# A change to a kernel

A Trainium2 kernel in raw Bass. Each change is traced through the code before it is run; then its result is given, and at the end why.

## The inputs

From the reference program:

~~~python
D_MODEL = 1024
BATCH = 1
SEQ = 1024
DEPTH = 1
DEC_BATCH = 8
DEC_SEQ = 4
PAST_LEN = 8192
PAGE_SIZE = 128
H_A = 4
HD_A = 128
D_A = H_A * HD_A
CONV_W = 4
GDN_CHUNK = 64
H_B = 4
DH_B = 64
D_B = H_B * DH_B
SGU_CHUNK = 128
H_C = 4
N_C = 64
D_C = H_C * N_C
RANK_W = 64
RANK_A = 64
RANK_G = 128
D_MIX = D_A + D_B + D_C
AB_SPLITS = (D_A, D_A, D_A, D_A, H_A, H_A, D_B, D_B)
C_SPLITS = (D_C, D_C, D_C, RANK_W, RANK_A, RANK_G)
C_OFF = sum(AB_SPLITS)
N_C_IN = sum(C_SPLITS)
N_IN = C_OFF + N_C_IN
N_GROUPS = 4
EXPERTS_PER_GROUP = 4
N_EXPERTS = N_GROUPS * EXPERTS_PER_GROUP
TOP_K_IN_GROUP = 2
D_FF_E = 512
NORM_EPS = 1e-6
LN_EPS = 1e-5
GN_EPS = 64e-5
kernel_name = "hymba_style_gdn_sgu_rwkv7_hmoe_step"
~~~

The reference program's inputs, by name, type and shape:

~~~text
x_prompt: float32 [1, 1024, 1024]
x_sample: float32 [8, 4, 1024]
state_gdn: float32 [1, 8, 4, 128, 128]
state_gdn_conv: float32 [1, 8, 3, 1536]
state_rwkv: float32 [1, 8, 4, 64, 64]
state_rwkv_shift: float32 [1, 8, 1024]
norm_mix: float32 [1, 1024]
norm_ffn: float32 [1, 1024]
norm_final: float32 [1024]
w_in: float32 [1, 1024, 3592]
gdn_conv_w: float32 [1, 4, 1536]
gdn_a_log: float32 [1, 4]
gdn_dt_bias: float32 [1, 4]
gdn_norm_w: float32 [1, 128]
sgu_ln_w: float32 [1, 256]
sgu_ln_b: float32 [1, 256]
sgu_w: float32 [1, 4, 128, 128]
sgu_b: float32 [1, 4, 128]
rwkv_mu: float32 [1, 1024]
rwkv_w0: float32 [1, 256]
rwkv_w_up: float32 [1, 64, 256]
rwkv_a0: float32 [1, 256]
rwkv_a_up: float32 [1, 64, 256]
rwkv_g_up: float32 [1, 128, 256]
rwkv_k_k: float32 [1, 256]
rwkv_k_a: float32 [1, 256]
rwkv_r_k: float32 [1, 4, 64]
rwkv_ln_w: float32 [1, 256]
rwkv_ln_b: float32 [1, 256]
w_out: float32 [1, 1024, 1024]
router_group_w: float32 [1, 1024, 4]
router_group_b: float32 [1, 4]
router_expert_w: float32 [1, 1024, 16]
router_expert_b: float32 [1, 16]
expert_w_gate: float32 [1, 16, 1024, 512]
expert_w_up: float32 [1, 16, 1024, 512]
expert_w_down: float32 [1, 16, 512, 1024]
~~~

## The kernel

This version passes the check below. Parts that the changes do not touch are left out, as marked.

~~~python
from contextlib import ExitStack
import math
import numpy as np
import concourse.bass as bass
from concourse import mybir
ds = bass.ds
F32 = mybir.dt.float32
U32 = mybir.dt.uint32
I32 = mybir.dt.int32
ALU = mybir.AluOpType
ACT = mybir.ActivationFunctionType
AX_X = mybir.AxisListType.X
P = 128
D = 1024
KD = D // P
SEQ = 1024
NT = SEQ // P
NB, TB = 8, 4
NS = NB * TB
NTOK = SEQ + NS
NEXT = NTOK + NB
TILES = NT + 1
CH = 352
H = 4
# ... lines 25 to 43 left out
NROWS = _at
# ... lines 45 to 53 left out
ROWS_SLOT, SLOTS, RING = 32, 96, 4
RESIDUAL_AT, ROUTE_SIZE = 2496, 448
SPARE = ROWS_SLOT * RING
ROUNDS = (SLOTS + 1) // RING + 1
TABLE = ROUNDS * RING + RING
ROUND = 1.5 * 2.0 ** 23
NE, NG, EPG, FF = 16, 4, 4, 512
# ... lines 61 to 67 left out
    def sb(self, name, *shape, dt=F32):
        return self.stack.enter_context(self.nc.sbuf_tensor(name, list(shape), dt))
def bc(ap, axis, n):
    u = ap.unsqueeze(axis)
    shape = list(u.shape)
    shape[axis] = n
    return u.to_broadcast(shape)
# ... lines 75 to 86 left out
BLOCKS = [slice(32 * b, 32 * b + 32) for b in range(4)]
def make_masks(pool, m, s):
# ... lines 89 to 94 left out
    def sel(view, pattern, base, chm, op=ALU.is_ge, fill=0.0):
# ... lines 96 to 129 left out
def build(nc, A, O, debug=None):
    with ExitStack() as root:
# ... lines 132 to 135 left out
        ps = root.enter_context(nc.psum_tensor("ps", [P, 8, 512], F32))
        C = Ctx(nc, root)
        m = Names()
        m.ident, m.ones, m.causal, m.blk64 = (C.sb(n, P, P) for n in ("ident", "ones", "causal", "blk64"))
        m.rw, m.lev = C.sb("rw_mask", P, 2, P), C.sb("lev_mask", P, 2, P)
        m.id32, m.after32 = C.sb("ident_blocks", P, 32), C.sb("minus_after_blocks", P, 32)
        m.causal4, m.rw4, m.blk4, m.seq4 = C.sb("causal4", NS, NS), C.sb("rw4_mask", NS, 2, NS), C.sb("blk4", NS, NS), C.sb("seq4", NS, NB)
        m.reset4 = C.sb("reset4", P, NS)
        vecs = C.sb("vecs", P, NROWS)
        m.omka = C.sb("one_minus_ka", P, 2)
# ... lines 146 to 153 left out
        Q = Ctx(nc, persist)
# ... lines 155 to 160 left out
        def vec(name, i=0, n=1):
            a = ROWS[name][0] + i
            return vecs[:, a:a + n]
        pre = [Q.sb(f"pre_{u}", P, 3 + SEQ + NB * (3 + TB)) for u in range(2)]
        kk = [pre[c][:, 0:NTOK] for c in range(2)]
        def place(name, off, *shape):
# ... lines 167 to 170 left out
        LATE = 14592
# ... lines 172 to 177 left out
        hT = place("hT", 4032, P, KD, NEXT)
        wbuf = [place(f"w_in_{u}", 12544 + 1024 * u, P, KD, P) for u in range(2)]
        wg = place("w_gate_cols", LATE, P, KD, 32)
        cst = place("conv_state_T", LATE + 256, P, 12, NB * 3)
# ... lines 182 to 207 left out
        at = {b: n for n, b in enumerate(order)}
# ... lines 209 to 245 left out
        early = sems("pre_", "zz z s w x0 out final".split())
        prompt_sems = Names(**{n: nc.alloc_semaphore(name="tp_" + n) for n in PROMPT_SEMS})
        prompt = prompt_stage(place, LATE, x_first, nc, A, O, prompt_sems, s, at["z3"] + 1, early, ps, m, g, gc_rows, near_inv)
        with nc.Block() as block:
            @block.sync
            def _(sp):
# ... lines 252 to 277 left out
                for dst, src in (
# ... lines 279 to 285 left out
                    sp.dma_start(dst, src).then_inc(s.small, 16)
# ... lines 287 to 370 left out
            def _(pe):
                def scaled_tile(i):
                    n, b = rows(i), 4 + 2 * (i % 2)
                    pe.wait_ge(s.dg, i + 1)
                    if i >= 2:
                        pe.wait_ge(s.hT, i - 1)
                    for k in range(KD):
                        last = pe.matmul(ps[:, b + k // 4, (k % 4) * P:(k % 4) * P + n], x[i][0:n, k * P:k * P + P], dg[i % 2][0:n, 0:n],
                                         start=True, stop=True)
                    last.then_inc(s.xT, 1)
# ... lines 381 to 436 left out
                scaled_tile(0)
                pe.wait_ge(s.rows, 16)
                pe.transpose(ps[:, 3, 0:KD], rowtab[0:KD], m.ident[0:KD, 0:KD]).then_inc(s.setupT, 1)
                for i in range(1, 4):
                    scaled_tile(i)
                begin("v0")
                pe.wait_ge(s.hT, 3)
                chunk("v0", 0)
                for i in range(4, 7):
# ... lines 446 to 453 stand in the diff
                for b in range(12):
                    pe.transpose(ps[:, 3, 24 * b:24 * b + 24], cs_in[:, b * P:b * P + P], m.ident[0:24, 0:24])
# ... lines 456 to 461 stand in the diff
                columns("v1")
# ... lines 463 to 480 left out
                def gate_columns():
                    pe.wait_ge(s.small, 16 * 11)
                    pe.wait_ge(s.vout, 3)
                    for k in range(KD):
                        for c in range(4):
                            pe.matmul(ps[NS * c:NS * c + NS, 6, 0:256], wg[:, k, :], hT[:, k, 256 * c:256 * c + 256], start=(k == 0), stop=(k == KD - 1))
# ... lines 487 to 494 left out
                def log_decay_sums():
# ... lines 496 to 500 left out
                    pe.matmul(ps[:, 6, 448:480], m.ones[0:NS, :], gsel[:].rearrange("p b h -> p (b h)"), start=True, stop=True).then_inc(s.gate_pe, 1)
# ... lines 502 to 521 left out
                def part(n, *cs):
                    def parts():
                        if n == 0 and cs[0] == 0:
                            pe.wait_ge(s.gate_act, GATE_ACT["rows"])
                        if n == 3 and cs[0] == 0:
                            pe.wait_ge(s.near_read, 1)
                        for c in cs:
                            norm_chunk(n, c)
                    return parts
                def near_grams_a():
                    pe.wait_ge(s.nrm_done, 4)
                    pe.wait_ge(s.nrm_ln, 3 * 3)
                    for t in range(NT):
                        for h in range(H):
                            n = ((t % 4) * H + h) * 32
                            for b, r in enumerate(BLOCKS):
# ... lines 538 to 540 left out
                def near_grams_c(e):
                    def go():
# ... lines 543 to 545 left out
                        for h in range(H):
                            q, n = slice(64 * (h % 2), 64 * (h % 2) + 64), (2 * e + h // 2) * 32
                            for r in BLOCKS:
# ... lines 549 to 555 stand in the diff
                         ("c4", 2): [near_grams_c(4), near_grams_c(5)], ("c5", 0): [near_grams_c(6), near_grams_c(7)]}
                block("c2")
                block("c3")
# ... lines 559 to 590 left out
            def _(act):
# ... lines 592 to 601 left out
                def out(b, dst, f, bias=0.0):
                    act.wait_ge(s.pj, at[b] + 1)
                    act.activation(dst.rearrange("p (a n) -> p a n", n=CH), pbank(b)[:, :, 0:CH], f, bias=bias).then_inc(s.ev, 1)
                def out_conv(j):
                    b, u = f"q{j}", j % 2
                    act.wait_ge(s.pj, at[b] + 1)
                    if j == 0:
                        act.wait_ge(s.vec, 1)
# ... lines 610 to 638 left out
                def norm_logs(n, *cs):
                    dst = acc[n] if n < 2 else rs
                    if n == 3:
                        act.wait_ge(s.nrm_done, 9)
                    for c in cs:
                        act.wait_ge(s.nrm, 3 * n + c + 1)
                        act.activation(dst[:, c * CH:c * CH + CH], ps[:, 6 + (n + c) % 2, 0:CH], ACT.Ln, bias=L2_EPS).then_inc(s.nrm_ln, 1)
                def norm_exp(n):
                    dst = acc[n] if n < 2 else rs
                    act.drain()
                    act.activation(dst, dst, ACT.Exp, scale=-0.5).then_inc(s.rs, 1)
# ... lines 650 to 696 left out
                act.drain()
                act.wait_ge(s.decay, 1)
# ... lines 699 to 707 stand in the diff
                act.wait_ge(s.pj, at["tails"] + 1)
                act.activation(tails_rows.rearrange("p (a n) -> p a n", n=512), pbank("tails")[0:27], ACT.Copy).then_inc(s.ev, 1)
                norm_logs(2, 0, 1, 2)
# ... lines 711 to 713 left out
                norm_logs(3, 0, 1, 2)
# ... lines 715 to 721 left out
                for j in range(2):
                    out(f"l{j}", lw[:, j, :], ACT.Sigmoid, vec("rwkv_w0", j))
                for j in range(2):
                    out(f"l{2 + j}", bb[:, j, :], ACT.Sigmoid, vec("rwkv_a0", j))
# ... lines 726 to 750 left out
            def _(dve):
                for u in range(2):
                    dve.memset(pre[u][:, 0:3], 0.0)
                dve.memset(st4[:], 1.0)
                dve.drain()
                dve.sem_inc(s.vec, 1)
# ... lines 757 to 762 left out
                def channels(i):
                    n, b = rows(i), 4 + 2 * (i % 2)
                    dve.wait_ge(s.xT, i + 1)
                    dve.tensor_tensor(hT[:, :, tokens(i):tokens(i) + n], ps[:, b:b + 2, :].rearrange("p a (k n) -> p (a k) n", n=P)[:, :, 0:n],
                                      bc(vec("norm_mix", 0, KD), 2, n), ALU.mult).then_inc(s.hT, 1)
                dve.wait_ge(s.ident, 1)
                diagonal(0)
                dve.wait_ge(s.setupT, 1)
                dve.tensor_copy(vecs[:, 0:KD], ps[:, 3, 0:KD]).then_inc(s.vec, 1)
                dve.drain()
                for i in range(TILES):
# ... lines 774 to 787 stand in the diff
                def last_tokens(half):
                    dve.wait_ge(s.shT, half + 1)
# ... lines 790 to 796 left out
                def centre(i):
                    t0, k, n = batches[i]
                    src = ps[0:n, 6:8, :].rearrange("p a (h d) -> p (a h) d", d=HC)[:, 0:k * H, :]
                    mu, var, c3, s3 = stat(i, 0), stat(i, 1), of_batch(i, vc), of_batch(i, sqv)
# ... lines 801 to 805 left out
                    dve.tensor_tensor(c3, src, bc(mu, 2, HC), ALU.subtract).then_inc(s.vc, 1)
                    dve.drain()
                    dve.tensor_tensor(s3, c3, c3, ALU.mult)
                    dve.drain()
                    dve.tensor_reduce(var, s3, AX_X, ALU.add).then_inc(s.var, 1)
                def scale(i):
                    t0, k, n = batches[i]
                    c3 = of_batch(i, vc)
                    c2 = vc[0:n, t0:t0 + k].rearrange("p t h d -> p t (h d)")
# ... lines 815 to 819 left out
                    dve.tensor_tensor(c2, c2, bc(lnwb[0:n, 1, :], 1, k), ALU.add).then_inc(s.vn, 1)
                def gate(i):
# ... lines 822 to 824 left out
                    for c in range(2):
                        o = tmp.rearrange("p t h d -> p (t h d)")[:, c * 512:c * 512 + k * n]
                        src = ps[:, 6:8, :].rearrange("p a (j c n) -> p (a j) c n", j=2, c=2)[:, 0:k, c, 0:n]
                        dst = ub[:, c, tokens(t0):tokens(t0) + k * n]
# ... lines 829 to 869 left out
                def removal_key(c):
                    dve.drain()
                    dve.tensor_scalar(kk[c], cb[:, 2 + c, :], vec("rwkv_k_k", c), None, ALU.mult).then_inc(s.kr, 1)
# ... lines 873 to 908 left out
                def near_a():
# ... lines 910 to 917 left out
                    dve.tensor_tensor(LcA[:], LcA[:], bc(m.id32[:], 1, NT * H), ALU.add).then_inc(s.near_rows, 1)
                def near_c():
# ... lines 920 to 924 left out
                    dve.tensor_tensor(LcC[:], LcC[:], bc(m.id32[:], 1, NT * H), ALU.add).then_inc(s.near_rows, 1)
# ... lines 926 to 989 left out
                for c in range(2):
                    dve.scalar_tensor_tensor(kc_part, bb[:, c, :], vec("rwkv_k_a", c), cb[:, 2 + c, :], ALU.mult, ALU.mult)
                    dve.drain()
                    dve.scalar_tensor_tensor(cb[:, 2 + c, :], cb[:, 2 + c, :], m.omka[:, c:c + 1], kc_part, ALU.mult, ALU.add).then_inc(s.kc, 1)
# ... lines 994 to 1026 left out
        nc.clear_and_free_semaphores(list(prompt_sems.values()) + list(s.values()))
        nc.all_engine_barrier()
# ... lines 1029 to 1035 stand in the diff
        moe_sems = sems("e_", MOE_SEMS)
        output_stage(nc, A, O, sems("o_", TAIL_SEMS), early, moe_sems, ps, m, g, x_first, route, h2_rows, sum_rows, gc_sample)
        experts(nc, A, O, moe_sems, sems("f_", FIN_SEMS), ps, m, g, route, h2_rows, sum_rows)
# ... lines 1039 to 1043 left out
def prompt_stage(place, late, x_first, nc, A, O, s, pr, z3, early, ps, m, g, gc_rows, near_inv):
    at_end = [0]
    def sb(name, *shape):
        at_end[0] += math.prod(shape[1:]) + 7 & ~7
        return place("p_" + name, at_end[0] - (math.prod(shape[1:]) + 7 & ~7), *shape)
# ... lines 1049 to 1055 left out
    S, XA, vnew = sb("S", P, H, P), sb("XA", P, H, P), sb("vnew", P, H, P)
# ... lines 1057 to 1069 left out
    gq, at, KR = [gq0, gq1], [at0, at1], [KR0, KR1]
# ... lines 1071 to 1077 left out
    two = lambda a: a.rearrange("p (c n) -> p c n", c=2)
# ... lines 1079 to 1083 left out
    def pool_tiles(pool):
# ... lines 1085 to 1126 left out
        for t in range(-1, NT):
# ... lines 1128 to 1148 left out
            if t >= 0:
                pool.tensor_tensor(rk[:], g.cb[:, 0:2, cols(t)], g.cb[:, 2:4, cols(t)], ALU.mult)
                pool.drain()
                pool.tensor_tensor(rk[:], rk[:], bc(g.vec("rwkv_r_k", 0, 2), 2, P), ALU.mult).then_inc(s.bon, 1)
# ... lines 1153 to 1172 left out
    def pe_tiles(pe, columns_z3):
# ... lines 1174 to 1179 left out
        for t in range(-1, NT):
# ... lines 1181 to 1291 left out
            def norm_sum():
                pe.wait_ge(s.sqo, now)
                pe.wait_ge(s.Sup, now)
                pe.matmul(ps[:, 4, :], m.ones[:], flat(sq[:]), start=True, stop=True).then_inc(s.osum, 1)
# ... lines 1296 to 1505 left out
    def dve_tiles(dve):
# ... lines 1507 to 1520 left out
        for t in range(-1, NT):
# ... lines 1522 to 1566 left out
            def gated():
                dve.wait_ge(s.sqo, now)
                dve.scalar_tensor_tensor(g.zg[:, :, cols(t)], bank(6), g.vec("gdn_norm_w"), g.zg[:, :, cols(t)], ALU.mult, ALU.mult).then_inc(s.og, 1)
# ... lines 1570 to 1617 left out
    def sp_tiles(sp):
# ... lines 1619 to 1641 left out
        sp.dma_start(x_first[:], A["x_prompt"][0, 0:P]).then_inc(early.x0, 16)
# ... lines 1643 to 1662 left out
    S = [g.qkv[:, 8 + h, 0:SEQ].rearrange("p (b v) -> p b v", b=NB) for h in range(H)]
# ... lines 1664 to 1671 left out
def output_stage(nc, A, O, s, pre, moe_sems, ps, m, g, x_first, route, h2_rows, sum_rows, gc_sample):
    wo = g.qkv[:, 0:KD, 0:D]
    S, zin, Z = sample_views(g)
# ... lines 1675 to 1685 left out
    with ExitStack() as st:
        T = Ctx(nc, st)
        kbm, pairs_of = T.sb("s_k_windows", P, H, 36 * NB), T.sb("pairs_of_choices", P, 2 * TILES, ROWS_SLOT)
        wr = T.sb("w_router", P, KD, 32)
        T.sb("up_to_residual", P, RESIDUAL_AT - ROUTE_SIZE - H * 36 * NB - 2 * TILES * ROWS_SLOT - KD * 32)
        xy = T.sb("residual", P, NT, D)
        T.sb("under_residual_first", P, D)
        ssq = T.sb("ffn_ssq", P, TILES, 2)
        part = T.sb("logit_parts", P, P)
# ... lines 1695 to 1699 left out
        place = T.sb("r_place", P, 2, TILES, NG + NE)
        before_t = T.sb("r_chosen_before", P, TILES - 1, NE)
        valid = route.valid
        strict = T.sb("strictly_before", P, P)
        iota = T.sb("iota_row", P, P)
        sel = T.sb("choice_onehot", P, 2, TILES, NE)
        sel2 = T.sb("choice_product", P, 2, TILES, NE)
        sels = T.sb("chosen", P, TILES, NE)
        rank = T.sb("rank", P, TILES, NE)
# ... lines 1709 to 1716 left out
        Aid = g.ub[:].rearrange("p a n -> p (a n)")[:, 2 * TILES * ROWS_SLOT:6 * TILES * ROWS_SLOT].rearrange("p (a n) -> p a n", n=2 * ROWS_SLOT)
        den = T.sb("r_choice_den", P, TILES)
        Arow, Bcol = row_choice_views(g)
# ... lines 1720 to 1724 left out
        kdec, Xs, vnew, on, sj = (wide(a) for a in range(5))
# ... lines 1726 to 1729 left out
        LB, at, atq, gct = (g.cb[:, 2, 896 + a * NS:928 + a * NS] for a in range(4))
# ... lines 1731 to 1737 left out
        q = [slice(NS * h, NS * h + NS) for h in range(H)]
        r = [slice(64 * (h % 2), 64 * (h % 2) + 64) for h in range(H)]
# ... lines 1740 to 1744 left out
            return ps[:, (4 if i == LAST else 2) + a, :].rearrange("p (k n) -> p k n", n=P)
        logit_bank = lambda i: 7 if i == LAST else 2
# ... lines 1747 to 1753 stand in the diff
            @block.sync
            def _(sp):
                sp.dma_start(gch, gc_sample.partition_broadcast(P)).then_inc(s.gql, 16)
                for h in range(H):
                    sp.dma_start(gct[q[h], :], gc_sample[h, :].partition_broadcast(NS)).then_inc(s.gql, 16)
                sp.dma_start(xy[:, 1, :], A["x_prompt"][0, P:2 * P]).then_inc(s.x0, 16)
                sp.dma_start(wr[:, :, 0:NG], A["router_group_w"][0].rearrange("(k p) c -> p k c", p=P)).then_inc(s.wr, 16)
                sp.dma_start(wr[:, :, NG:NG + NE], A["router_expert_w"][0].rearrange("(k p) c -> p k c", p=P)).then_inc(s.wr, 16)
                sp.dma_start(rb[:, 0:NG], A["router_group_b"][0].partition_broadcast(P)).then_inc(s.wr, 16)
                sp.dma_start(rb[:, NG:NG + NE], A["router_expert_b"][0].partition_broadcast(P)).then_inc(s.wr, 16)
                sp.wait_ge(pre.final, 16 * 3)
# ... lines 1765 to 1770 left out
                for i in range(6):
                    out_rows(i)
                    if i == 0:
                        sp.wait_ge(s.zeros, 1)
                        for spare_of in (h2_rows, sum_rows):
                            sp.dma_start(spare_of[NTOK:NTOK + SPARE, :].rearrange("(r p) d -> p r d", p=ROWS_SLOT),
# ... lines 1777 to 1794 left out
                sp.wait_ge(s.xo, 16 * (TILES + 2))
            @block.gpsimd
# ... lines 1797 to 1803 stand in the diff
                pool.tensor_tensor(ax[:], ac[:], g.lw[:, :, sm], ALU.subtract).then_inc(s.aex, 1)
                pool.memset(kbm[:], 0.0)
# ... lines 1806 to 1818 left out
                pool.tensor_tensor(windows(kbm[:]), by_seq(g.qkv[:, 4:8, sm]), by_seq(egn), ALU.mult)
# ... lines 1820 to 1830 left out
                pool.wait_ge(s.zadd, 1)
                for h in range(H):
                    zz = Z[r[h], :, :, h // 2, r[h]]
                    last = pool.tensor_tensor(zz, zz, bc(el[r[h], h // 2, :].rearrange("p (q b) -> p q b", q=2), 3, HC), ALU.mult)
                last.then_inc(s.zdec, 1)
                pool.wait_ge(s.row, 1)
                for c in range(2):
                    of_c = slice(c * TILES, c * TILES + TILES)
                    pool.tensor_tensor(Aid[:, of_c, 0:ROWS_SLOT], Arow[:, of_c], behind[:], ALU.mult).then_inc(s.id, 1)
            @block.tensor
            def _(pe):
                def project(i, half, ks=range(KD)):
                    n = rows(i)
                    if i >= 1 and ks[0] == 0:
                        pe.wait_ge(s.x2, 2 * (i - 1) + half + 1)
                    for k in ks:
                        last = pe.matmul(ps[0:n, half, :], mix[k][:, where(i)], wo[:, k, half * 512:half * 512 + 512], start=(k == 0), stop=(k == KD - 1))
                    if ks[-1] == KD - 1:
                        last.then_inc(s.out, 1)
                def transposes(i, halves=(0, 1)):
# ... lines 1851 to 1853 left out
                    elif i >= 1:
                        pe.wait_ge(s.hT, i)
# ... lines 1856 to 1861 left out
                def router(i, halves=(0, 1)):
# ... lines 1863 to 1865 left out
                    for a in halves:
                        if i == LAST and a == 1:
                            pe.wait_ge(s.hTd, 1)
                        else:
                            pe.wait_ge(s.hT, i + 1)
                        for k in range(4 * a, 4 * a + 4):
                            last = pe.matmul(ps[BLOCKS[k % 4], logit_bank(i), 32:32 + n], wr[:, k, :], h2T[u][:, k, 0:n], start=a == 0, stop=a == 1)
                    if halves[-1] == 1:
                        last.then_inc(s.lp, 1)
                def logits(i):
                    n = rows(i)
                    pe.wait_ge(s.lpc, i + 1)
                    pe.matmul(ps[0:n, logit_bank(i), 0:W], part[:, 0:n], m.id32[:, 0:W], start=True, stop=True).then_inc(s.lg, 1)
                def project_around(i, middle):
                    project(i, 1, range(4))
                    middle()
                    project(i, 1, range(4, KD))
                def both(dst, w, cols, start=False, stop=False):
                    for c in range(2):
                        last = pe.matmul(dst, w, sel[:, c, cols].rearrange("p t e -> p (t e)"), start=start and c == 0, stop=stop and c == 1)
                    return last
                def ranks_first():
# ... lines 1888 to 1905 stand in the diff
                        for j in range(2):
# ... lines 1907 to 1909 left out
                def masks_by_head():
                    pe.wait_ge(s.i4, 1)
                    pe.wait_ge(s.zc, 1)
                    e = i4[0:NS].rearrange("p h n -> p (h n)")
# ... lines 1914 to 1955 left out
                def residuals():
                    pe.wait_ge(s.kqd, 1)
                    pe.wait_ge(pre.s, 16 * H)
# ... lines 1959 to 2023 left out
                def state_out():
                    pe.wait_ge(s.zdec, 1)
                    for b in range(NB):
                        for j in range(2):
                            a = 2 * b + j
# ... lines 2029 to 2037 stand in the diff
                transposes(0)
                level_y()
                project(2, 0)
# ... lines 2041 to 2045 left out
                project(3, 0)
# ... lines 2047 to 2051 left out
                project(4, 0)
# ... lines 2053 to 2056 left out
                project(5, 0)
# ... lines 2058 to 2067 left out
                project(7, 0)
# ... lines 2069 to 2073 left out
                project(8, 0, range(4))
                logits(6)
                project(8, 0, range(4, KD))
                transposes(7)
                project(8, 1, range(4))
                transposes(8, (0,))
                router(7)
                project(8, 1, range(4, KD))
# ... lines 2082 to 2088 left out
                for c in range(2):
                    pe.wait_ge(s.id, c + 1)
# ... lines 2091 to 2101 stand in the diff
                    n, u = rows(i), i % 2
                    act.wait_ge(s.x2, 2 * i + 2)
# ... lines 2104 to 2115 left out
                def parts_out(i):
# ... lines 2117 to 2119 left out
                    act.activation(part[:, 0:n], ps[:, logit_bank(i), 32:32 + n], ACT.Copy).then_inc(s.lpc, 1)
                def to_channels(i):
# ... lines 2122 to 2127 left out
                    last.then_inc(s.hT, 1)
# ... lines 2129 to 2200 left out
                for a, (t0, t1) in enumerate(parts):
                    act.wait_ge(s.exd, a + 1)
                    act.activation(route.exps[:, t0:t1], route.exps[:, t0:t1], ACT.Exp).then_inc(s.ex, 1)
            @block.vector
            def _(dve):
                def residual(i, half):
                    n = rows(i)
                    if i:
                        dve.wait_ge(s.out, 2 * i + half - 1)
                    else:
                        dve.wait_ge(pre.out, half + 1)
                    x = x_tile(i)[:, half * 512:half * 512 + 512]
                    dve.tensor_tensor(x, x, ps[0:n, half, :], ALU.add).then_inc(s.x2, 1)
# ... lines 2214 to 2216 left out
                    dve.wait_ge(s.rs, i + 1)
                    dve.scalar_tensor_tensor(L[0:n, t, :], ps[0:n, logit_bank(i), 0:W], ssq[0:n, i, 0:1], rb[0:n], ALU.mult, ALU.add).then_inc(s.lgd, 1)
# ... lines 2219 to 2224 stand in the diff
                dve.memset(pairs_of[:], 0.0)
                dve.memset(before_t[:, 0], 0.0)
# ... lines 2227 to 2235 left out
                dve.tensor_tensor(strict[:], m.causal[:], m.ident[:], ALU.subtract)
                dve.tensor_tensor_scan(iota[:], m.ones[:], m.ones[:], 0.0, ALU.mult, ALU.add)
# ... lines 2238 to 2240 left out
                dve.tensor_reduce(back[:], strict[:], AX_X, ALU.add)
                dve.drain()
                dve.tensor_scalar(back[:], back[:], -4.0, None, ALU.mult)
                dve.tensor_scalar(spare[:], iota[:, 0:ROWS_SLOT], 4.0, 4.0 * NTOK, ALU.mult, ALU.add)
                dve.tensor_scalar(quad[:], quad[:], 1.0 - 4.0 * ROWS_SLOT, 4.0 * (NTOK + P - 1), ALU.mult, ALU.add)
                dve.drain()
                dve.tensor_scalar(ids[:], ids[:], back[:], None, ALU.add)
                dve.tensor_tensor(quad[:], quad[:], back[:], ALU.add)
                dve.drain()
# ... lines 2250 to 2257 stand in the diff
                dve.wait_ge(s.gql, 16 * (H + 1))
                dve.tensor_scalar(at, gct, GC, 0.0, ALU.subtract, ALU.min).then_inc(s.dtp, 1)
# ... lines 2260 to 2265 left out
                residual(0, 1)
# ... lines 2267 to 2274 left out
                dve.wait_ge(s.x0, 16)
                residual(1, 0)
                dve.wait_ge(s.wr, 16 * 4)
                dve.tensor_tensor(wr[:], wr[:], bc(g.vec("norm_ffn", 0, KD), 2, 32), ALU.mult).then_inc(s.wrn, 1)
                residual(1, 1)
# ... lines 2280 to 2339 left out
                def choose(t0, t1):
                    V = L[:, t0:t1].rearrange("p t (s k) -> p (t s) k", k=EPG)
                    n = (t1 - t0) * (1 + NG)
                    pair = pairs_of[:].rearrange("p a n -> p (a n)")[:, 0:16 * n].rearrange("p (s k) -> p s k", k=16)
                    for d in range(1, EPG):
                        last = 5 * (EPG - 1 - d) + 1
                        dve.tensor_tensor(pair[:, :, d:d + last:5], V[:, :, d:EPG], V[:, :, 0:EPG - d], ALU.is_gt)
                        dve.tensor_tensor(pair[:, :, 4 * d:4 * d + last:5], V[:, :, 0:EPG - d], V[:, :, d:EPG], ALU.is_ge)
                    dve.drain()
                    places = better[:, t0 * (1 + NG):t1 * (1 + NG)]
                    step(dve.tensor_reduce, places, pair.rearrange("p s (i j) -> p s i j", j=EPG), AX_X, ALU.add)
                    of = lambda a, b: better[:, a * (1 + NG):b * (1 + NG)].rearrange("p (t s) k -> p t (s k)", s=1 + NG)
                    dve.tensor_scalar(place[:, 0, t0:min(t1, NT)], of(t0, min(t1, NT)), 0.0, None, ALU.is_equal)
                    if t1 > NT:
                        dve.tensor_scalar(place[:, 0, NT:TILES], of(NT, TILES), 0.0, valid[:], ALU.is_equal, ALU.mult)
                    step(dve.tensor_scalar, place[:, 1, t0:t1], of(t0, t1), 1.0, None, ALU.is_equal)
                    for c in range(2):
                        last = dve.tensor_tensor(by_place(sel[:, c, t0:t1]), bc(place[:, 0, t0:t1, 0:NG], 2, EPG),
                                                 place[:, c, t0:t1, NG:W].rearrange("p t (g e) -> p t e g", e=EPG), ALU.mult)
                    return last
                def exponents(t0, t1):
                    dve.tensor_reduce(gmx[:, t0:t1], L[:, t0:t1, 0:NG], AX_X, ALU.max)
                    for c in range(2):
                        dve.tensor_tensor(by_place(sel2[:, c, t0:t1]), by_place(sel[:, c, t0:t1]), el[:, t0:t1], ALU.mult)
                    dve.drain()
                    dve.tensor_tensor(route.exps[:, t0:t1, 0:NG], L[:, t0:t1, 0:NG], bc(gmx[:, t0:t1], 2, NG), ALU.subtract)
                    step(dve.tensor_reduce, top[:, :, t0:t1], sel2[:, :, t0:t1], AX_X, ALU.add)
                    dve.tensor_tensor(route.exps[:, t0:t1, NG], top[:, 1, t0:t1], top[:, 0, t0:t1], ALU.subtract).then_inc(s.exd, 1)
                residual(7, 1)
                logits(6)
                residual(8, 0)
                dve.drain()
                choose(*parts[0])
                dve.drain()
                step(dve.tensor_tensor, sels[:, 0:NT - 1], sel[:, 0, 0:NT - 1], sel[:, 1, 0:NT - 1], ALU.add)
                for t in range(NT - 1):
                    last = step(dve.tensor_tensor, before_t[:, t + 1], before_t[:, t], sels[:, t], ALU.add)
                last.then_inc(s.chosen, 1)
                logits(7)
                residual(8, 1)
                dve.wait_ge(s.h2p, TILES + 1)
                dve.tensor_copy(h2T[LAST % 2][:, 4:8, 0:rows(LAST)], xT_of(LAST, 1)[:, :, 0:rows(LAST)]).then_inc(s.hTd, 1)
# ... lines 2382 to 2389 stand in the diff
                step(dve.tensor_scalar, ntile[:], totals, 1.0 / ROWS_SLOT, -(ROWS_SLOT + 1.0) / (2 * ROWS_SLOT), ALU.mult, ALU.add)
                step(dve.tensor_scalar, ntile[:], ntile[:], ROUND, None, ALU.add)
                step(dve.tensor_scalar, ntile[:], ntile[:], 1.0 - ROUND, 2.0, ALU.add, ALU.max)
                step(dve.tensor_tensor_scan, incl[:], m.ones[:, 0:NE], ntile[:], 0.0, ALU.mult, ALU.add)
                step(dve.tensor_tensor, first[:], incl[:], ntile[:], ALU.subtract)
                dve.wait_ge(s.ex, 2)
                step(dve.tensor_reduce, den[:], route.exps[:, :, 0:NG], AX_X, ALU.add)
                step(dve.scalar_tensor_tensor, den[:], route.exps[:, :, NG], 1.0, den[:], ALU.add, ALU.mult)
                step(dve.reciprocal, route.w[:, 0], den[:])
                step(dve.tensor_tensor, route.w[:, 1], route.exps[:, :, NG], route.w[:, 0], ALU.mult)
                step(dve.tensor_scalar, route.w[:, :, NT], route.w[:, :, NT], route.valid[:], None, ALU.mult)
                dve.wait_ge(s.rank, 1)
                step(dve.scalar_tensor_tensor, rank[:], bc(first[:], 1, TILES), float(ROWS_SLOT), ranks, ALU.mult, ALU.add)
                step(dve.tensor_tensor, sel2[:], sel[:], bc(rank[:], 1, 2), ALU.mult)
                step(dve.tensor_reduce, rk[:], sel2[:], AX_X, ALU.add)
                step(dve.tensor_scalar, fl[:], rk[:], 1.0 / ROWS_SLOT, -(ROWS_SLOT - 1.0) / (2 * ROWS_SLOT), ALU.mult, ALU.add)
                step(dve.tensor_scalar, fl[:], fl[:], ROUND, None, ALU.add)
                step(dve.tensor_scalar, sk[:], fl[:], -ROUND, None, ALU.add)
                step(dve.scalar_tensor_tensor, fl[:], sk[:], -float(ROWS_SLOT), rk[:], ALU.mult, ALU.add)
                pairs = lambda a: a.rearrange("p c t -> p (c t)")
                dve.tensor_tensor(Arow, bc(iota[:, 0:ROWS_SLOT], 1, 2 * TILES), bc(pairs(fl[:]), 2, ROWS_SLOT), ALU.is_equal).then_inc(s.row, 1)
                dve.wait_ge(s.row, 1)
                for c in range(2):
                    of_c = slice(c * TILES, c * TILES + TILES)
                    dve.tensor_tensor(Aid[:, of_c, ROWS_SLOT:2 * ROWS_SLOT], Arow[:, of_c], bc(route.w[:, c], 2, ROWS_SLOT), ALU.mult).then_inc(s.rw, 1)
                    dve.tensor_tensor(Bcol[:, of_c], bc(iota[:, 0:TABLE], 1, TILES), bc(sk[:, c], 2, TABLE), ALU.is_equal).then_inc(s.slot, 1)
                dve.memset(route.first[:, 0:1], 0)
                dve.tensor_copy(route.first[:, 1:NE + 1], first[:])
                dve.tensor_copy(route.first[:, NE + 1:NE + 2], incl[:, NE - 1:NE])
                dve.tensor_scalar(by_ring[:], ring_at[:], incl[:, NE - 1:NE], 1.0 / RING, ALU.add, ALU.mult)
                step(dve.tensor_scalar, fours[:], incl[:, NE - 1:NE], 1.0 / RING, (2.0 - RING + 1.0) / (2 * RING), ALU.mult, ALU.add)
                dve.tensor_scalar(by_ring[:], by_ring[:], ROUND, None, ALU.add)
                step(dve.tensor_scalar, fours[:], fours[:], ROUND, None, ALU.add)
                dve.tensor_scalar(route.first[:, NE + 4:NE + 4 + RING], by_ring[:], -ROUND, 16.0, ALU.add, ALU.mult)
# ... lines 2424 to 2430 stand in the diff
                dve.wait_ge(s.table, 3)
                dve.tensor_copy(route.weight[:], table_w)
# ... lines 2433 to 2455 left out
def experts(nc, A, O, s, f, ps, m, g, route, h2_rows, sum_rows):
    with ExitStack() as st:
        T = Ctx(nc, st)
# ... lines 2459 to 2482 left out
        with nc.Block() as block:
# ... lines 2484 to 2492 left out
            def _(sp):
# ... lines 2494 to 2511 left out
                sp.wait_ge(s.gu, bound(sp, NE - 2))
# ... lines 2513 to 2517 left out
                for t in range(TILES):
                    sp.wait_ge(f.y, t + 1)
                    dst = O["y_prompt"][0, t * P:t * P + P, :] if t < NT else O["y_sample"].rearrange("b t d -> (b t) d")
                    sp.dma_start(dst, x[t][0:n[t]]).then_inc(f.out, 16)
                sp.wait_ge(f.out, 16 * TILES)
            @block.gpsimd
            def _(pool):
                def gather(r):
                    pool.indirect_dma_start(ring[r][:], None, quarter_rows,
                                            bass.IndirectOffsetOnAxis(ap=idx[:, r:r + 1], axis=0)).then_inc(in_ring[r], 16)
                def next_rows(q, r, loads, copies):
                    pool.wait_ge(in_ring[r], 16 * loads)
                    pool.wait_ge(s.xTp, q + 1)
                    if copies is not None:
                        pool.wait_ge(s.xg, q)
                        pool.wait_ge(s.ix, copies)
                    pool.tensor_copy(idx[:, r:r + 1], route.token[:, ds(q + RING, 1)]).then_inc(s.ix, 1)
                    if copies is not None or r:
                        gather((r + RING - 1) % RING)
                    pool.tensor_copy(xg[:], ring[r][:]).then_inc(s.xg, 1)
                def add_rows(q, r, stored, copies):
# ... lines 2539 to 2541 left out
                    pool.wait_ge(s.ix, copies)
# ... lines 2543 to 2553 stand in the diff
                    next_rows(r + RING, r, 2, RING + 2 * r + 1)
                with pool.Fori(1, m) as i:
                    for r in range(RING):
                        q = RING * i + r
                        add_rows(q, r, i + 1 if r == RING - 1 else i, RING + 2 * q)
                        next_rows(q + RING, r, i + 2, RING + 2 * q + 1)
# ... lines 2560 to 2568 left out
            def _(pe):
# ... lines 2570 to 2581 left out
                def down_before(q, u, loads):
                    pe.wait_ge(in_d[u], 16 * loads)
                    pe.wait_ge(s.hT, q)
# ... lines 2585 to 2608 left out
            def _(act):
# ... lines 2610 to 2616 left out
                def rows_out(q, r, stored=None):
# ... lines 2618 to 2620 left out
                    act.activation(y[r][:], y_bank[:, 0:QD], ACT.Copy, scale=route.weight[:, ds(q, 1)]).then_inc(s.acc, 1)
# ... lines 2622 to 2632 left out
                act.wait_ge(f.ones, 1)
# ... lines 2634 to 2642 left out
            def _(dve):
# ... lines 2644 to 2649 left out
                def channels(q):
                    dve.wait_ge(s.xTp, q + 2)
                    dve.tensor_tensor(xT[:], xr[:], bc(nf, 2, ROWS_SLOT), ALU.mult).then_inc(s.xT, 1)
                def hidden(q, first=False):
# ... lines 2654 to 2658 left out
                    dve.transpose(heT[:], he[:]).then_inc(s.hT, 1)
                dve.memset(ssq[:], 1.0).then_inc(f.ones, 1)
# ... lines 2661 to 2719 left out
~~~

## The check

Each version is built for the chip and then run in the instruction-level simulator with its race detector on. The run must end, and the outputs must be finite and agree with the reference within bounds. A version can fail by a data race, a semaphore race, a deadlock, NaN or inf, wrong values, a read of memory that it has not written, or a refusal by the build. The simulator fills memory that was never written with NaN and refuses most reads of bytes that still belong to an earlier tile. The race detector takes semaphore waits and drains, with what follows from them, as order. Queue order serves between TensorE's matmuls and transposes, except in the row-tile case below; on another engine it does not order a compute instruction's write after an earlier compute instruction's read, whatever the distance. It also counts as data races, when nothing orders them, two engines on one PSUM bank and 32-partition quadrant, reads included; two matmuls from different row tiles of one tiling mode into one bank and quadrant; and two Pool instructions in which different Q7 cores both read or both write the same 16 partitions, the cores being counted from each operand's start partition. A wait on an engine's compute instruction covers its earlier compute instructions. Most reads of SBUF or PSUM bytes last written under another tensor's name are refused, padding included.

## Change 1, to the kernel above

~~~diff
--- before.py
+++ after.py
@@ -446,8 +446,6 @@
                     scaled_tile(i)
                 pe.wait_ge(s.hT, 6)
                 chunk("v0", 1)
-                for i in range(7, TILES):
-                    scaled_tile(i)
                 pe.wait_ge(s.vec, 2)
                 pe.wait_ge(s.cs, 16 * (len(ROWS) + 1))
                 pe.transpose(ps[:, 3, 352:352 + NROWS], rowtab, m.ident[0:NROWS, 0:NROWS])
@@ -456,6 +454,8 @@
                 for k in range(KD):
                     last = pe.transpose(ps[:, 3, 288 + NB * k:288 + NB * k + NB], hp_in[:, k * P:k * P + P], m.ident[0:NB, 0:NB])
                 last.then_inc(s.setupT, 1)
+                for i in range(7, TILES):
+                    scaled_tile(i)
                 pe.wait_ge(s.hT, TILES)
                 pe.wait_ge(s.hT, TILES + 1)
                 chunk("v0", 2).then_inc(s.pj, 1)
@@ -549,7 +549,7 @@
                                 last = pe.matmul(ps[r, 6 + h % 2, n:n + 32], eac[e % 4][q, h // 2, r], eax[e % 4][q, h // 2, r], start=True, stop=True)
                         last.then_inc(s.near_gram, 1)
                     return go
-                steps = {("c2", 0): [part(0, 0, 1)], ("c2", 1): [part(0, 2)], ("c2", 2): [part(1, 0, 1)], ("c3", 0): [part(1, 2)],
+                steps = {("c2", 0): [part(0, 0, 1)], ("c3", 0): [part(0, 2)], ("c3", 1): [part(1, 0, 1)], ("c3", 2): [part(1, 2)],
                          ("c6", 0): [part(2, 0, 1)], ("c6", 1): [part(2, 2)], ("c6", 2): [near_grams_a],
                          ("c7", 1): [part(3, 0, 1)], ("c7", 2): [part(3, 2)],
                          ("c4", 0): [near_grams_c(0), near_grams_c(1)], ("c4", 1): [near_grams_c(2), near_grams_c(3)],
@@ -699,9 +699,8 @@
                 act.activation(decA[:], decA[:], ACT.Exp).then_inc(s.near_exp, 1)
                 norm_logs(0, 0, 1, 2)
                 norm_exp(0)
-                norm_logs(1, 0, 1)
                 out_shift(2)
-                norm_logs(1, 2)
+                norm_logs(1, 0, 1, 2)
                 norm_exp(1)
                 square(0)
                 out_shift(3)
@@ -774,14 +773,15 @@
                     if i + 1 < TILES:
                         diagonal(i + 1)
                     channels(i)
+                    if i == 6:
+                        dve.wait_ge(s.setupT, 2)
+                        dve.tensor_copy(vecs[:, KD:NROWS], ps[:, 3, 352 + KD:352 + NROWS])
+                        dve.drain()
+                        dve.tensor_scalar(m.omka[:], vec("rwkv_k_a", 0, 2), -1.0, 1.0, ALU.mult, ALU.add)
+                        dve.tensor_copy(hT[:, :, NTOK:NEXT], ps[:, 3, 288:288 + KD * NB].rearrange("p (k b) -> p k b", b=NB))
+                        dve.tensor_copy(cst[:].rearrange("p a b -> p (a b)"), ps[:, 3, 0:12 * 24]).then_inc(s.hT, 1)
                 for u in range(2):
                     dve.memset(shift[u][:, 0:1], 0.0)
-                dve.wait_ge(s.setupT, 2)
-                dve.tensor_copy(vecs[:, KD:NROWS], ps[:, 3, 352 + KD:352 + NROWS])
-                dve.drain()
-                dve.tensor_scalar(m.omka[:], vec("rwkv_k_a", 0, 2), -1.0, 1.0, ALU.mult, ALU.add)
-                dve.tensor_copy(hT[:, :, NTOK:NEXT], ps[:, 3, 288:288 + KD * NB].rearrange("p (k b) -> p k b", b=NB))
-                dve.tensor_copy(cst[:].rearrange("p a b -> p (a b)"), ps[:, 3, 0:12 * 24]).then_inc(s.hT, 1)
                 dve.wait_ge(s.masks, 1)
                 dve.wait_ge(s.sgT, 1)
                 dve.tensor_tensor(sguT[:], ps[:, 6, :].rearrange("p (h t) -> p h t", h=H), bc(m.causal[:], 1, H), ALU.mult).then_inc(s.sgTd, 1)
@@ -1029,7 +1029,7 @@
         F = Ctx(nc, root)
         route = Names(w=F.sb("choice_weights", P, 2, TILES), token=F.sb("slot_rows", P, TABLE, dt=U32),
                       idx=F.sb("gather_rows", P, RING, dt=U32), exps=F.sb("choice_exps", P, TILES, NG + 1), valid=F.sb("valid_sample_row", P, 1),
-                      i4=F.sb("ident_by_head", 2 * NS, H, NS),
+                      i4=F.sb("ident_by_head", P, H, NS),
                       weight=F.sb("slot_weights", P, TABLE), first=F.sb("first_slot", P, NE + 4 + RING, dt=U32))
         h2_rows = nc.dram_tensor("h2_rows", [NTOK + SPARE, D], F32, kind="Internal").ap()
         sum_rows = nc.dram_tensor("sum_rows", [NTOK + SPARE, D], F32, kind="Internal").ap()
@@ -1747,7 +1747,7 @@
         parts = ((0, NT - 1), (NT - 1, TILES))
         counts, totals, table, table4 = ps[:, 6, 0:TILES * NE], ps[:, 3, 0:NE], ps[:, 4, 0:TABLE], ps[:, 5, 0:TABLE]
         table_w = ps[:, 7, 128:128 + TABLE]
-        once = place[0:2 * ROWS_SLOT].rearrange("p c t n -> p (c t n)")[:, 0:TABLE]
+        once = place.rearrange("p c t n -> p (c t n)")[:, 0:TABLE]
         i4 = route.i4
         by_group = lambda a: a.rearrange("p h n -> p (h n)")
         with nc.Block() as block:
@@ -1797,7 +1797,8 @@
             def _(pool):
                 pool.tensor_copy(i4[0:NS], bc(m.ident[0:NS, 0:NS], 1, H))
                 pool.tensor_copy(l4[:], bc(m.lev[0:NS, 1, 0:NS], 1, H)).then_inc(s.i4, 1)
-                pool.tensor_copy(i4[NS:2 * NS], bc(m.ident[NS:2 * NS, NS:2 * NS], 1, H))
+                for b in BLOCKS[1:]:
+                    pool.tensor_copy(i4[b], bc(m.id32[b], 1, H))
                 pool.drain()
                 pool.memset(krm[:], 0.0)
                 pool.wait_ge(s.scan, 1)
@@ -1888,18 +1889,17 @@
                     pe.wait_ge(s.chosen, 1)
                     n = (NT - 1) * NE
                     both(counts[:, 0:n], strict[:], slice(0, NT - 1), start=True)
-                    pe.matmul(counts[:, 0:n], m.ones[:], before_t[:, 0:NT - 1].rearrange("p t e -> p (t e)"), start=False, stop=True)
+                    pe.matmul(counts[:, 0:n], m.ones[:], before_t[:, 0:NT - 1].rearrange("p t e -> p (t e)"), start=False, stop=False)
+                    for t in range(NT - 1, TILES):
+                        pe.matmul(counts[:, t * NE:t * NE + NE], m.ones[:], before_t[:, NT - 1], start=False, stop=False)
                 def ranks_last():
                     pe.wait_ge(s.chosen, 2)
                     a, b, c = ((NT - 1 + x) * NE for x in range(3))
                     pe.matmul(totals, m.ones[:], before_t[:, NT - 1], start=True, stop=False)
-                    both(totals, m.ones[:], slice(NT - 1, NT))
-                    both(totals, m.ones[:], slice(NT, TILES), stop=True).then_inc(s.tot, 1)
-                    both(counts[:, a:b], strict[:], slice(NT - 1, NT), start=True)
-                    pe.matmul(counts[:, a:b], m.ones[:], before_t[:, NT - 1], start=False, stop=True)
-                    both(counts[:, b:c], strict[:], slice(NT, TILES), start=True)
-                    pe.matmul(counts[:, b:c], m.ones[:], before_t[:, NT - 1], start=False, stop=False)
-                    both(counts[:, b:c], m.ones[:], slice(NT - 1, NT), stop=True).then_inc(s.rank, 1)
+                    pe.matmul(totals, m.ones[:], sels[:, NT - 1], start=False, stop=False)
+                    pe.matmul(totals, m.ones[:], sels[:, NT], start=False, stop=True).then_inc(s.tot, 1)
+                    pe.matmul(counts[:, b:c], m.ones[:], sels[:, NT - 1], start=False, stop=False)
+                    pe.matmul(counts[:, a:c], strict[:], sels[:, NT - 1:TILES].rearrange("p t e -> p (t e)"), start=False, stop=True).then_inc(s.rank, 1)
                 def state_in():
                     pe.wait_ge(pre.z, 16 * 2 * H)
                     for b in range(NB):
@@ -2029,9 +2029,9 @@
                             last = pe.transpose(ps[:, 4 + a // 4, (a % 4) * P:(a % 4) * P + P], Z[:, b // 4, b % 4, j, :], m.ident[:])
                     last.then_inc(s.zo, 1)
                 state_in()
+                project(1, 0)
                 masks_by_head()
                 grams_a()
-                project(1, 0)
                 grams_c()
                 flip()
                 project(1, 1)
@@ -2091,11 +2091,12 @@
                     pe.wait_ge(s.rw, c + 1)
                     pe.wait_ge(s.slot, c + 1)
                     for a in range(c * TILES, c * TILES + TILES):
-                        last = pe.matmul(table[0:2 * ROWS_SLOT], Aid[:, a, :], Bcol[:, a, :], start=(a == 0), stop=(a == 2 * TILES - 1))
+                        last = pe.matmul(table[64 * (a % 2):64 * (a % 2) + 64], Aid[:, a, :], Bcol[:, a, :], start=a < 2, stop=a >= 2 * TILES - 2)
                 last.then_inc(s.table, 1)
                 pe.wait_ge(s.once, 1)
-                pe.matmul(table4, by_group(i4[0:NS]), once[0:NS], start=True, stop=True).then_inc(s.table, 1)
-                pe.matmul(table_w, by_group(i4[NS:2 * NS]), once[NS:2 * NS], start=True, stop=True).then_inc(s.table, 1)
+                for dst, of in ((table4, BLOCKS[0::2]), (table_w, BLOCKS[1::2])):
+                    pe.matmul(dst, by_group(i4[of[0]]), once[of[0]], start=True, stop=False)
+                    pe.matmul(dst, by_group(i4[of[1]]), once[of[1]], start=False, stop=True).then_inc(s.table, 1)
             @block.scalar
             def _(act):
                 def norm(i):
@@ -2219,6 +2220,8 @@
                 for j in range(2):
                     last = dve.tensor_tensor_scan(ac[:, j, :], m.reset4[:], g.lw[:, j, sm], 0.0, ALU.mult, ALU.add)
                 last.then_inc(s.scan, 1)
+                dve.wait_ge(pre.x0, 16)
+                residual(0, 0)
                 for j in range(2):
                     last = dve.scalar_tensor_tensor(srk[:, j, :], g.cb[:, j, sm], g.vec("rwkv_r_k", j), g.cb[:, 2 + j, sm], ALU.mult, ALU.mult)
                 last.then_inc(s.bon, 1)
@@ -2250,8 +2253,6 @@
                 dve.tensor_tensor(behind[:], bc(ids[:], 2, ROWS_SLOT), bc(spare[:], 1, TILES), ALU.subtract)
                 dve.drain()
                 dve.tensor_scalar(behind[:, NT, :], behind[:, NT, :], valid[:], None, ALU.mult)
-                dve.wait_ge(pre.x0, 16)
-                residual(0, 0)
                 dve.wait_ge(s.mk, 1)
                 dve.tensor_copy(mk[:], ps[:, 4, 0:171]).then_inc(s.mkc, 1)
                 dve.drain()
@@ -2382,8 +2383,9 @@
                 exponents(*parts[0])
                 logits(8)
                 dve.drain()
-                choose(*parts[1]).then_inc(s.chosen, 1)
+                choose(*parts[1])
                 dve.drain()
+                dve.tensor_tensor(sels[:, NT - 1:TILES], sel[:, 0, NT - 1:TILES], sel[:, 1, NT - 1:TILES], ALU.add).then_inc(s.chosen, 1)
                 exponents(*parts[1])
                 ranks = counts.rearrange("p (t e) -> p t e", e=NE)
                 dve.wait_ge(s.tot, 1)
@@ -2424,7 +2426,7 @@
                 dve.tensor_scalar(route.first[:, NE + 2:NE + 3], fours[:], 1.0 - ROUND, None, ALU.add)
                 dve.tensor_scalar(route.first[:, NE + 3:NE + 4], fours[:], -ROUND, None, ALU.add)
                 dve.wait_ge(s.table, 1)
-                dve.tensor_copy(once, table[0:2 * ROWS_SLOT]).then_inc(s.once, 1)
+                dve.tensor_copy(once, table).then_inc(s.once, 1)
                 dve.wait_ge(s.table, 2)
                 dve.tensor_scalar(route.idx[:], table4[:, 0:RING], quad[:], None, ALU.add)
                 dve.tensor_scalar(route.token[:], table4, quad[:], None, ALU.add)
@@ -2543,11 +2545,14 @@
                     pool.tensor_copy(sidx[:, (r + 1) % RING:(r + 1) % RING + 1], sum_of[:, ds(q + 1, 1)]).then_inc(s.ix, 1)
                     pool.indirect_dma_start(quarter_sums, bass.IndirectOffsetOnAxis(ap=sidx[:, r:r + 1], axis=0), y[r][:], None,
                                             compute_op=ALU.add).then_inc(out_y[r], 16)
-                for r in range(RING):
+                for r in range(2):
+                    gather(r)
+                next_rows(0, 0, 1, None)
+                for r in range(2, RING):
                     gather(r)
                 m = more_rounds(pool)
-                for r in range(RING):
-                    next_rows(r, r, 1, r if r else None)
+                for r in range(1, RING):
+                    next_rows(r, r, 1, r)
                 pool.wait_ge(s.st, 1)
                 for r in range(RING):
                     add_rows(r, r, 1 if r == RING - 1 else None, RING + 2 * r)
~~~

### Trace

1. Hunks in order.
   - PE: `scaled_tile(7)` and `scaled_tile(8)` move behind the bank 3 transposes that raise `s.setupT` to 2.
   - PE `steps`: norm parts (0,2), (1,0,1), (1,2) move to c3 steps 0, 1, 2; banks 6/7.
   - ACT: `out_shift(2)` now precedes all of `norm_logs(1, ...)`.
   - DVE: the `setupT` 2 copies move into trip i = 6; `s.hT`.
   - `i4` grows from 64 to 128 partitions; `once` covers 128 partitions; Pool fills blocks 1 to 3 of `i4` from `m.id32`.
   - `ranks_first`/`ranks_last`: `counts` (bank 6) and `totals` (bank 3) sums regrouped on `sels`.
   - PE: `project(1, 0)` before `masks_by_head()`; DVE: `residual(0, 0)` earlier.
   - PE: `table` (bank 4) in two 64-partition halves; `table4` (bank 5) and `table_w` (bank 7) each the sum of two matmuls.
   - DVE: `sels[:, 7:9]` added, carrying `s.chosen`; `once` copied from all of `table`.
   - Pool in `experts`: `next_rows(0, ...)` between gathers 1 and 2.

2. Setup order. Does `s.hT` still mean what its waiters assume? Trips 0..6 give `hT` = 7, the setup copies 8, `channels(7)` 9, `channels(8)` 10. `scaled_tile(7)` waits `hT` 6, which is `channels(5)` on the same banks 6/7. `scaled_tile(8)` waits 7, which is `channels(6)` on banks 4/5. The PE waits for TILES+1 = 10 before chunk 2 of v0, and that covers the copies too. Can it lock? The DVE at i = 6 waits `setupT` 2. Before those transposes the PE needs `hT` 6, `vec` 2 and `s.cs`; the first two are already raised by the DVE and the third comes from DMAs. `diagonal(7)` precedes `channels(6)`, so `dg` 8 is there; `diagonal(8)` follows the copies, and only `scaled_tile(8)` needs it, after `setupT` 2. No cycle shows in the printed lines.

3. Norm parts. The banks rotate 6 + (n + c) % 2: (0,0) 6, (0,1) 7, (0,2) 6, (1,0) 7, (1,1) 6, (1,2) 7. The order of the parts is unchanged. ACT now waits at (0,2) for c3 step 0 before it evacuates c2. Does c3 need c2 evacuated? The body of `begin` is left out, as are lines 650-696, so the count it waits for cannot be read. With projection blocks alternating between two bank sets, c3 needs only the block before c2, and nothing printed contradicts that. Then `out_shift(2)` precedes (1,0), while the PE at (1,0) needs the log of (0,1), already done. No lock follows from what is printed.

4. `i4` and `once`. `i4` keeps H*NS = 128 floats per partition, so its space is unchanged. `once` takes 104 of `place`'s 2*9*20 = 360 floats. The Pool copies write partitions 32:64, 64:96 and 96:128, disjoint, with a `pool.drain()` before `memset(krm)`. The PE reads blocks 1 to 3 after waits on `s.id`, which later Pool instructions raise, so the writes are covered. `m.id32` is an identity per 32-block by its name and its use as `m.id32[:, 0:W]` in `logits`. Closed.

5. Ranks. Does the start=False matmul onto columns 112:144 accumulate stale data? The first matmul in `both(..., start=True)` clears the bits of the whole 2 KiB bank over all four quadrants, as the Trainium skill's PSUM page states of `first_mm`. The first write of columns 112:144 therefore overwrites and the next adds. Tile 7: `before_t[:, 7]` + strict·sels7. Tile 8: the same prefix + ones·sels7 + strict·sels8. The totals are prefix + sels7 + sels8. `sels[:, 7:9]` is written after a drain and raises `s.chosen` to 2 before `ranks_last` reads it. All these contract 128 rows, one row tile. No printed matmul starts a group in bank 6 between the two halves; lines left out cannot be checked.

6. Early residual. `project(1, 0)` waits `s.x2` 1, raised by `residual(0, 0)`, which precedes the DVE's wait on `s.mk`. The DVE waits `pre.x0` and `pre.out` first, semaphores of the earlier stage. The move on the PE is matched by the move on the DVE: closed.

7. `table`. Trips a = 0 and 1 have start=True into partitions 0:64 and 64:128; a = 16 and 17 stop. Each contracts 128 partitions, so only the column tile differs. a = 1 clears quadrants 2 and 3 only, leaving a = 0's bits. Rows 0:32 hold even-a ids, 32:64 even-a weights, 64:96 odd-a ids, 96:128 odd-a weights. The value layout suits `BLOCKS[0::2]` and `BLOCKS[1::2]`.

8. The sums of halves. The new lines are `pe.matmul(dst, by_group(i4[of[0]]), once[of[0]], start=True, stop=False)` and `pe.matmul(dst, by_group(i4[of[1]]), once[of[1]], start=False, stop=True)`. For `table4` the first contracts partitions 0:32, row tile 0, and the second partitions 64:96, row tile 64. Both use 32-row tiles with all 128 columns (`by_group` gives H*NS = 128), so the tiling mode is one. Both write `ps[:, 5, 0:104]`, all four quadrants of bank 5. Does anything order them? No wait lies between: `s.once` is waited before both, and `s.table` is raised only by the second. Queue order would serve inside one row tile. Across row tiles it does not: the Trainium skill's PSUM page says different row tiles cannot access one bank at the same time and that software must synchronise them; measured collisions there gave error 1004 at four or more columns, and here there are 104.

9. Does a full-column output or the accumulation flag exempt the pair? The rule is by row tile, bank and quadrant, with no such exception. The replaced lines used row tile 0 into bank 5 and row tile 32 into bank 7, so they shared no bank. `near_grams_c` likewise gives its two 64-row tiles different banks through `6 + h % 2`. `table_w` repeats the fault with row tiles 32 and 96 in bank 7. The suspicion stands.

10. Gathers. `next_rows(0, 0, 1, None)` waits `in_ring[0]` 16, so gather 0 has finished with `idx[:, 0]`. Gathers 2 and 3 read columns 2 and 3, still untouched. `next_rows(1, 1, 1, 1)` then reissues gather 0. The `ix` counts are unchanged: 1 after r = 0, 2 after r = 1. What raises the first `s.xTp` is left out; nothing printed makes it need gather 2 or 3.

11. Weighing. Steps 2 to 7 and 10 leave only doubts over hidden lines. Step 8 is in the instruction stream itself on every schedule: two unordered matmuls from row tiles 0 and 64 into all quadrants of bank 5, then 32 and 96 into bank 7. The operands are legal and the arithmetic is right, so neither a build refusal nor wrong values is expected to come first. The forecast is a data race, first at `table4`.

Verdict before the run: it fails with a data race (chance of passing: 5 in 100).

### Result

The version failed with a data race.

~~~text
PsumBankConflict: PSUM bank conflict (core 0): PE WRITE(ps) and the earlier PE WRITE(ps) both use PSUM bank 5, partitions 0-31, and nothing orders them: the earlier instruction is PE instruction #2887 and engine PE is only synchronized with PE instructions through #2886. PSUM collision: two Tensor Engine matmuls from different row tiles (stationary operands at SBUF partitions 0 and 64, tiling mode 32x128) write the same PSUM bank quadrant (partitions 0-127 and 0-127) without ordering. The PE array runs different row tiles of one tiling mode concurrently; on trn2 this is NRT error 1004 (PSUM_COLLISION) at 4 or more fp32 columns per matmul and silently wrong sums at 1-2 columns.
Prior Instruction I-6563 :  PE Matmult wait:S[o_once]>=1 out=[dt.float32@ps_set+2560:[[4096, 128], [1, 104]]] in=[dt.float32@r_place_set:[[360, 32], [1, 104]], dt.float32@ident_by_head_set:[[128, 32], [1, 128]]] start_tensor_calc=True stop_tensor_calc=False tile_size=(32, 128) tile_position=(0, 0) 
Current Instruction I-6564 :  PE Matmult out=[dt.float32@ps_set+2560:[[4096, 128], [1, 104]]] in=[dt.float32@r_place_set+23040:[[360, 32], [1, 104]], dt.float32@ident_by_head_set+8192:[[128, 32], [1, 128]]] start_tensor_calc=False stop_tensor_calc=True tile_size=(32, 128) tile_position=(64, 0)  update:S[o_table]++1
~~~

## Trying a fix

Steps 8 and 9 found it: PE I-6563 (`once[of[0]]`, tile position (0, 0)) and I-6564 (`once[of[1]]`, position (64, 0), mode 32x128) both write bank 5 and nothing orders them. The `table_w` pair, row tiles 32 and 96 in bank 7, needs the same completion wait.

~~~diff
--- before.py
+++ after.py
@@ -2095,6 +2095,10 @@
                 last.then_inc(s.table, 1)
                 pe.wait_ge(s.once, 1)
-                for dst, of in ((table4, BLOCKS[0::2]), (table_w, BLOCKS[1::2])):
-                    pe.matmul(dst, by_group(i4[of[0]]), once[of[0]], start=True, stop=False)
+                halves = ((table4, BLOCKS[0::2]), (table_w, BLOCKS[1::2]))
+                for dst, of in halves:
+                    last = pe.matmul(dst, by_group(i4[of[0]]), once[of[0]], start=True, stop=False)
+                last.then_inc(s.once, 1)
+                pe.wait_ge(s.once, 2)
+                for dst, of in halves:
                     pe.matmul(dst, by_group(i4[of[1]]), once[of[1]], start=False, stop=True).then_inc(s.table, 1)
             @block.scalar
~~~

The first halves go to banks 5 and 7 and so share none. The wait for `s.once` 2 covers both before either second half accumulates. The new increment follows the PE's own wait for 1, so that wait is safe, and `s.table` still reaches 2 and 3 after the finished sums. The risks are a left-out use of `s.once` and a hidden fault in the later gather order or table values; both look small. Chance of passing: 85 in 100.

The patched version passed the check.

The run confirms that completion of the first halves, awaited through `s.once` 2, orders both pairs; the patched version was not run on a chip. This cures the fault and keeps the split table. It gives up overlap within each pair, and the shared wait also holds `table4`'s second half behind `table_w`'s first, slightly more order than bank 5 needs. The run shows no trouble from left-out uses of `s.once`.

## Why change 1 failed

The deciding rule is in the check's statement and the Trainium skill's PSUM page: queue order does not hold across row tiles, and two row tiles of one tiling mode may not write one bank and quadrant together. Before the change, `table4` and `table_w` were one matmul each, in different banks, so no order between them was needed. A chip would meet the fault too: that page measured error 1004 from four fp32 columns per matmul.

The trace in hindsight. Steps 8 and 9 decided it, and step 9 rightly refused an exemption and named what kept the replaced lines apart. The pair in bank 7 was not reached by the failing run; the patched version orders it with the same wait, so no run shows that fault alone. Steps 3, 5 and 10 leaned on left-out lines (the body of `begin`, matmuls between the two rank halves, the first `s.xTp`). The patched version keeps those edits and passes, so the simulator found no fault in them; that says nothing about a chip.

To carry over. When work is split into matmuls over different partition slices, accumulating or not, check whether the slices are different row tiles of one tiling mode writing one PSUM bank and quadrant: queue order and the accumulate flag do not order them, so they need a wait on completion or an explicit drain between them, or separate banks or quadrants, or operands in one row tile.
